# A change to a kernel

A Trainium2 kernel in Tile. Each change is traced through the code before it is run; then its result is given, and at the end why.

## The inputs

From the reference program:

~~~python
D_MODEL = 2048
BATCH = 1
SEQ = 256
DEPTH = 1
HEAD_DIM = 128
NSA_HEADS = 8
NSA_KV_HEADS = 2
CMP_LEN = 32
CMP_STRIDE = 16
CMP_HIDDEN = 2 * HEAD_DIM
SEL_BLOCK = 64
SEL_TOP_N = 16
NSA_WINDOW = 512
NSA_Q_CHUNK = 64
SWA_HEADS = 8
SWA_KV_HEADS = 2
SWA_WINDOW = 128
MOBA_HEADS = 8
MOBA_KV_HEADS = 2
MOBA_BLOCK = 256
MOBA_TOP_K = 3
MOBA_Q_CHUNK = 16
BAND_BLOCK = 128
N_BUCKETS = 32
BUCKET_MAX_DIST = 128
TOTAL_HEADS = NSA_HEADS + SWA_HEADS + MOBA_HEADS
N_BRANCHES = 3
MIX_WIDTH = NSA_HEADS * HEAD_DIM
D_FF = 4 * D_MODEL
RMS_EPS = 1e-6
NEG_INF = -1e30
FORCE_SCORE = 1e30
TINY = 1e-30
SPLIT_POINTS = tuple(int(v) for v in np.cumsum(SPLIT_SIZES)[:-1])
D_IN = sum(SPLIT_SIZES)
kernel_name = 'hybrid_nsa_swa_moba_block'
_drawn_inputs = setup_inputs
def setup_inputs(seed: int = 0) -> dict:
    key = jax.random.key(seed)
    ks = jax.random.split(key, 14)
    def nrm(k, shape, scale):
        return jax.random.normal(k, shape, jnp.float32) * scale
    out_scale = (2 * DEPTH) ** -0.5
    return {
        'x': nrm(ks[0], (BATCH, SEQ, D_MODEL), 1.0),
        'w_in': nrm(ks[1], (DEPTH, D_MODEL, D_IN), D_MODEL ** -0.5),
        'cmp_pos': nrm(ks[2], (DEPTH, 2, CMP_LEN, HEAD_DIM), 0.1),
        'cmp_w1': nrm(ks[3], (DEPTH, 2, CMP_LEN * HEAD_DIM, CMP_HIDDEN), (CMP_LEN * HEAD_DIM) ** -0.5),
        'cmp_w2': nrm(ks[4], (DEPTH, 2, CMP_HIDDEN, HEAD_DIM), CMP_HIDDEN ** -0.5),
        'swa_sinks': nrm(ks[5], (DEPTH, SWA_HEADS), 1.0),
        'w_branch': nrm(ks[6], (DEPTH, N_BRANCHES, MIX_WIDTH, D_MODEL), MIX_WIDTH ** -0.5),
        'w_out': nrm(ks[7], (DEPTH, D_MODEL, D_MODEL), D_MODEL ** -0.5 * out_scale),
        'w_mlp_in': nrm(ks[8], (DEPTH, D_MODEL, D_FF), D_MODEL ** -0.5),
        'w_mlp_out': nrm(ks[9], (DEPTH, D_FF, D_MODEL), D_FF ** -0.5 * out_scale),
        'norm_mix': 1.0 + nrm(ks[10], (DEPTH, D_MODEL), 0.02),
        'norm_mlp': 1.0 + nrm(ks[11], (DEPTH, D_MODEL), 0.02),
        'norm_final': 1.0 + nrm(ks[12], (D_MODEL,), 0.02),
        'rel_bias': nrm(ks[13], (N_BUCKETS, TOTAL_HEADS), 0.5),
    }
def setup_inputs(seed=0):
    import zlib
    import numpy as np
    out = dict(_drawn_inputs(seed))
    spreads = {}
    factors = {'cmp_pos': 5.363,
     'swa_sinks': 45.06,
     'norm_mix': 8.0,
     'norm_mlp': 10.901,
     'norm_final': 8.474}
    for name, (base, spread) in spreads.items():
        noise = np.random.default_rng([zlib.crc32(name.encode()), seed]).standard_normal(out[name].shape)
        drawn = base * np.exp(spread * noise) if base else spread * noise
        out[name] = jnp.asarray(drawn.astype(out[name].dtype))
    for name, factor in factors.items():
        out[name] = (out[name] * factor).astype(out[name].dtype)
    return out
~~~

## The kernel

This version passes the check below.

~~~python
from contextlib import ExitStack
import concourse.bass as bass
import concourse.tile as tile
from concourse import mybir
from concourse._compat import with_exitstack
from concourse.masks import make_identity
F32 = mybir.dt.float32
F32R = mybir.dt.float32r
AF = mybir.ActivationFunctionType
OP = mybir.AluOpType
AX = mybir.AxisListType
S = 256
D = 2048
KT = D // 128
FF = 8192
NEG = -1e30
TINY = 1e-30
EPS = 1e-6
SCALE = 128.0 ** -0.5
NB = 383
AHEAD = 3
RAWS = 4
AQ, AKC, AVC, AKS, AVS, AKW, AVW = 0, 1024, 1280, 1536, 1792, 2048, 2304
BQ, BK, BV = 2584, 3608, 3864
CQ, CK, CV = 4120, 5144, 5400
GATE = 5656
@with_exitstack
def hybrid_block(ctx: ExitStack, tc: tile.TileContext, x, w_in, cmp_pos, cmp_w1, cmp_w2, swa_sinks,
                 w_branch, w_out, w_mlp_in, w_mlp_out, norm_mix, norm_mlp, norm_final, rel_bias,
                 onehot, rmask, cmask, out):
    nc = tc.nc
    big = ctx.enter_context(tc.tile_pool(name="big", bufs=6))
    ring = ctx.enter_context(tc.tile_pool(name="ring", bufs=4))
    cst = ctx.enter_context(tc.tile_pool(name="cst", bufs=1))
    att = ctx.enter_context(tc.tile_pool(name="att", bufs=1))
    psum = ctx.enter_context(tc.tile_pool(name="psum", bufs=2, space=bass.MemoryType.PSUM))
    dram = ctx.enter_context(tc.tile_pool(name="dram", bufs=1, space=bass.MemoryType.DRAM))
    ctx.enter_context(tc.manual_schedule())
    def bigt(shape, dt, name):
        return big.tile(shape, dt, name=name, tag="big")
    def bank(name="bank"):
        return psum.tile([128, 512], F32, name=name, tag="at")
    def obank(name="obank"):
        return psum.tile([128, 512], F32, name=name, tag="o")
    def pair(name="pair"):
        return psum.tile([128, 2, 512], F32, name=name, tag="mm")
    steps = []
    tasks = []
    def add(src, a, b, mm, pre=None, post=None):
        steps.append((src, a, b, mm, pre, post))
    loaded = {}
    def load(j):
        src, a, b = steps[j][:3]
        loaded[j] = ring.tile([128, a, b], F32, name="raw", tag="raw", bufs=RAWS)
        nc.sync.dma_start(loaded[j], src)
    def fetch(j):
        if j not in loaded:
            load(j)
        raw = loaded.pop(j)
        a, b = steps[j][1:3]
        hi = ring.tile([128, a, b], F32R, name="hi", tag="hi")
        lo = ring.tile([128, a, b], F32R, name="lo", tag="lo")
        nc.scalar.activation(hi, raw, AF.Copy)
        nc.vector.tensor_tensor(lo, raw, hi.bitcast(F32), op=OP.subtract)
        return hi, lo
    def advance():
        while tasks:
            try:
                next(tasks[0][1])
                return
            except StopIteration:
                tasks.pop(0)
    def drain(name):
        while any(t[0] == name for t in tasks):
            advance()
    xt = bigt([128, 2, D], F32, "xt")
    def load_x(c0, c1):
        nc.sync.dma_start(xt[:, :, c0:c1], x[0, :, c0:c1].rearrange("(t p) d -> p t d", p=128))
    ident = cst.tile([128, 128], F32, name="ident")
    make_identity(nc, ident)
    mix_rows = att.tile([16, 128], F32, name="mix_rows", tag="Lc")
    nc.scalar.dma_start(mix_rows, norm_mix[0].rearrange("(a b) -> a b", b=128))
    rows = att.tile([80, 128], F32, name="rows", tag="P1l")
    nc.gpsimd.dma_start(rows[0:16, :], norm_mlp[0].rearrange("(a b) -> a b", b=128))
    nc.gpsimd.dma_start(rows[16:80, :], cmp_pos[0].rearrange("a l d -> (a l) d"))
    warm = cst.tile([128, 1], F32, name="warm")
    nc.vector.memset(warm, 0.0)
    nc.scalar.activation(warm, warm, AF.Exp)
    rb = cst.tile([32, 24], F32, name="rb")
    nc.gpsimd.dma_start(rb, rel_bias)
    oh = att.tile([32, NB], F32, name="oh", tag="P0")
    nc.gpsimd.dma_start(oh, onehot)
    rm = att.tile([24, NB], F32, name="rm", tag="hu")
    nc.gpsimd.dma_start(rm, rmask)
    cm = cst.tile([128, 2, 16], F32, name="cm")
    nc.gpsimd.dma_start(cm, cmask)
    sink = cst.tile([128, 8], F32, name="sink")
    nc.gpsimd.dma_start(sink, swa_sinks.to_broadcast([128, 8]))
    w2 = att.tile([128, 2, 2, 128], F32, name="w2", tag="P1")
    nc.gpsimd.dma_start(w2, cmp_w2[0].rearrange("s (a p) d -> p s a d", p=128))
    nhalf = cst.tile([128, 2], F32, name="nhalf")
    nc.vector.memset(nhalf, -0.5)
    ones = att.tile([128, 128], F32, name="ones", tag="Lc")
    nc.vector.memset(ones, 1.0)
    hm = cst.tile([128, 4], F32, name="hm")
    nc.vector.tensor_reduce(hm, ident.rearrange("p (h c) -> p h c", h=4), axis=AX.X, op=OP.add)
    part = cst.tile([128, 2, 4], F32, name="part")
    rs = cst.tile([128, 2], F32, name="rs")
    rsh = cst.tile([128, 2], F32, name="rsh")
    rbc = cst.tile([128, 256], F32, name="rbc")
    gains = cst.tile([128, 96], F32, name="gains")
    HT = [bigt([128, 8, 512], F32R, f"HT{i}") for i in range(2)]
    def split_scaled(tiles, k, src, g0):
        d = [tiles[(k + a) // 8][:, (k + a) % 8] for a in range(2)]
        g = [gains[:, g0 + k + a:g0 + k + a + 1] for a in range(2)]
        for a in range(2):
            nc.scalar.activation(d[a][:, 0:256], src[:, a], AF.Copy, scale=g[a])
        for a in range(2):
            nc.vector.scalar_tensor_tensor(d[a][:, 256:512], src[:, a], g[a], d[a][:, 0:256].bitcast(F32),
                                           op0=OP.mult, op1=OP.subtract)
    def gain_columns(src, c0, n):
        pc = obank("pc")
        nc.tensor.transpose(pc[:, 0:n], src, ident[0:n, 0:n])
        nc.vector.tensor_copy(gains[:, c0:c0 + n], pc[:, 0:n])
    def x_block(i):
        b = bank("xT").rearrange("p (a q) -> p a q", a=2)
        for a in range(2):
            k = 2 * i + a
            for tt in range(2):
                nc.tensor.transpose(b[:, a, tt * 128:(tt + 1) * 128], xt[:, tt, k * 128:(k + 1) * 128], ident)
        split_scaled(HT, 2 * i, b, 0)
    def first_norm():
        for _ in range(8):
            yield
        for c in range(4):
            for tt in range(2):
                squares(xt, tt, c)
            yield
        nc.vector.tensor_reduce(rs, part, axis=AX.X, op=OP.add)
        nc.vector.tensor_scalar(rs, rs, 1.0 / D, EPS, op0=OP.mult, op1=OP.add)
        nc.gpsimd.tensor_tensor(rs, rs, nhalf, op=OP.pow)
        nc.vector.tensor_scalar(rsh, rs, 0.5, None, op0=OP.mult)
        diag = att.tile([128, 2, 128], F32, name="diag", tag="L0")
        for tt in range(2):
            nc.vector.tensor_scalar(diag[:, tt], ident, rs[:, tt:tt + 1], None, op0=OP.mult)
        yield
        pr = obank("pr")
        nc.tensor.matmul(pr[:, 0:256], ones, diag.rearrange("p t q -> p (t q)"), start=True, stop=True)
        nc.vector.tensor_copy(rbc, pr[:, 0:256])
        yield
        gain_columns(rows, 16, 80)
    def bias_rows():
        pr = obank("pr")
        nc.tensor.matmul(pr[0:24, 0:NB], rb, oh, start=True, stop=True)
        nc.vector.tensor_tensor(rm, pr[0:24, 0:NB], rm, op=OP.add)
        yield
        nc.gpsimd.dma_start(scr[:, :, 0:NB], rm[:, None, :].to_broadcast([24, RB, NB]))
        load_master(0, 0)
        yield
    RB = 16
    scr = dram.tile([24, RB, 384], F32, name="scr")
    masters = {}
    def load_master(m, g):
        t = att.tile([128, 4, 256], F32, name="master")
        for a in range(128 // RB):
            nc.gpsimd.dma_start(
                t[a * RB:(a + 1) * RB],
                bass.AP(tensor=scr.tensor, offset=scr.offset + (m * 8 + g * 4) * RB * 384 + 127 - a * RB,
                        ap=[[383, RB], [RB * 384, 4], [1, 256]]))
        masters[m, g] = t
    def dmajor(w, c0, rhs, evac, kts=KT, pre=None, cuts=(0, 4, 8, 12, 16)):
        st = {}
        for k0, k1 in zip(cuts, cuts[1:]):
            src = w[k0 * 128:k1 * 128, c0:c0 + 256].rearrange("(k p) c -> p k c", p=128)
            def mm(hi, lo, k0=k0, k1=k1):
                if k0 == 0:
                    st["ps"] = pair()
                ps = st["ps"]
                for k in range(k1 - k0):
                    kt = k0 + k
                    r = rhs(kt)
                    for c in range(2):
                        cs = slice(c * 128, (c + 1) * 128)
                        if kt:
                            nc.tensor.matmul(ps[:, c, 0:256], lo[:, k, cs], r[:, 0:256],
                                             start=False, stop=False)
                        nc.tensor.matmul(ps[:, c, :], hi[:, k, cs], r, start=kt == 0, stop=kt == kts - 1)
                        if not kt:
                            nc.tensor.matmul(ps[:, c, 0:256], lo[:, k, cs], r[:, 0:256],
                                             start=False, stop=False)
            add(src, k1 - k0, 256, mm, pre if k0 == 0 else None,
                (lambda: evac(st["ps"])) if k1 == kts else None)
    def tmajor(w, c0, n, lhs, evac, kts=KT, kc=2, pre=None):
        st = {}
        for k0 in range(0, kts, kc):
            src = w[k0 * 128:(k0 + kc) * 128, c0:c0 + n].rearrange("(k p) c -> p k c", p=128)
            def mm(hi, lo, k0=k0):
                if k0 == 0:
                    st["ps"] = pair()
                ps = st["ps"]
                for k in range(kc):
                    kt = k0 + k
                    l = lhs(kt)
                    for tt in range(2):
                        o = ps[:, tt, 0:n]
                        lh = l[:, tt * 128:(tt + 1) * 128]
                        ll = l[:, 256 + tt * 128:256 + (tt + 1) * 128]
                        nc.tensor.matmul(o, lh, hi[:, k], start=kt == 0, stop=False)
                        nc.tensor.matmul(o, lh, lo[:, k], start=False, stop=False)
                        nc.tensor.matmul(o, ll, hi[:, k], start=False, stop=kt == kts - 1)
            add(src, kc, n, mm, pre if k0 == 0 else None,
                (lambda: evac(st["ps"])) if k0 + kc == kts else None)
    def hT(kt):
        return HT[kt // 8][:, kt % 8]
    def by_column(dst):
        nc.vector.tensor_tensor(dst, dst, rbc[:, None, :].to_broadcast([128, 2, 256]), op=OP.mult)
    def evac_d(dst, scaled=True):
        def f(ps):
            if scaled:
                drain("N")
            t = att.tile([128, 2, 256], F32, name="half")
            nc.scalar.activation(t, ps[:, :, 256:512], AF.Copy)
            nc.vector.tensor_tensor(dst, ps[:, :, 0:256], t, op=OP.add)
            if scaled:
                by_column(dst)
        return f
    def by_row(dst, ps, c0, n, func, scale):
        for tt in range(2):
            nc.scalar.activation(dst[:, tt], ps[:, tt, c0:c0 + n], func, scale=scale[:, tt:tt + 1])
    w = w_in[0]
    qT, kT, vt = {}, {}, {}
    def proj_q(m, c0, g):
        def pre():
            if g == 0:
                qT[m] = att.tile([128, 8, 256], F32, name="qT", bufs=2)
        def ev(ps):
            evac_d(qT[m][:, 2 * g:2 * g + 2])(ps)
        dmajor(w, c0 + g * 256, hT, ev, pre=pre)
    def proj_k(key, c0, scaled=True, **kw):
        def ev(ps):
            kT[key] = att.tile([128, 2, 256], F32, name="kv", tag="kv", bufs=4)
            evac_d(kT[key], scaled)(ps)
        dmajor(w, c0, hT, ev, **kw)
    def store_v(key, ps):
        v = vt[key] = att.tile([128, 2, 2, 256], F32R, name="vt", bufs=3)
        for tt in range(2):
            nc.scalar.activation(v[:, 0, tt], ps[:, tt, 0:256], AF.Copy, scale=rs[:, tt:tt + 1])
        for tt in range(2):
            nc.vector.scalar_tensor_tensor(v[:, 1, tt], ps[:, tt, 0:256], rs[:, tt:tt + 1],
                                           v[:, 0, tt].bitcast(F32), op0=OP.mult, op1=OP.subtract)
    def proj_v(key, c0):
        def ev(ps):
            store_v(key, ps)
        tmajor(w, c0, 256, hT, ev, kc=4)
    agate = cst.tile([128, 2, 24], F32, name="agate")
    def proj_vw():
        def ev(ps):
            store_v("w", ps)
            by_row(agate, ps, 256, 24, AF.Tanh, rsh)
            nc.vector.tensor_scalar(agate, agate, 1.0, 0.5, op0=OP.add, op1=OP.mult)
            tasks.append(("A", attn_a(0)))
            tasks.append(("A", attn_a(1)))
        tmajor(w, AVW, 280, hT, ev, kc=2)
    XF = {}
    craw = {}
    cps = {}
    kcT = cst.tile([128, 2, 32], F32, name="kcT")
    nc.vector.memset(kcT, 0.0)
    vcr = cst.tile([128, 2, 128], F32, name="vcr")
    fold = cst.tile([128, 32], F32, name="fold")
    nc.vector.tensor_reduce(fold, ident.rearrange("p (j c) -> p c j", j=4), axis=AX.X, op=OP.add)
    def build_blocks(s, key):
        if s == 0:
            XF["t"] = att.tile([128, 2, 32, 32], F32, name="xf", tag="qT", bufs=2)
            nc.vector.memset(XF["t"][:, :, :, 30:32], 0.0)
        xf = XF["t"][:, s]
        k = kT[key]
        by_column(k)
        for a in range(2):
            p = gains[:, 32 + s * 32 + a * 16:32 + s * 32 + (a + 1) * 16]
            for v in range(2):
                nc.vector.tensor_tensor(
                    xf[:, a * 16:(a + 1) * 16, v * 15:(v + 1) * 15],
                    k[:, v, a * 16:a * 16 + 240].rearrange("p (c b) -> p b c", b=16),
                    p[:, :, None].to_broadcast([128, 16, 15]), op=OP.add)
            yield
        yield
    def load_cmp(n):
        i, q = divmod(n, 4)
        if q == 0:
            craw[i] = bigt([128, 16, 256], F32, "craw")
        r0 = ((i % 2) * 16 + q * 4) * 128
        nc.sync.dma_start(craw[i][:, q * 4:(q + 1) * 4],
                          cmp_w1[0, i // 2, r0:r0 + 512, :].rearrange("(k p) c -> p k c", p=128))
    def compress(i):
        s, h = divmod(i, 2)
        if h == 0:
            drain("X%d" % s)
            cps[s] = obank("cps")
        ps = cps[s]
        for q in range(4):
            for j in range(4):
                nc.tensor.matmul(ps[j * 32:(j + 1) * 32, 0:256], XF["t"][:, s, h * 16 + q * 4 + j],
                                 craw[i][:, q * 4 + j], start=h == 0 and q == 0, stop=h == 1 and q == 3,
                                 skip_group_check=True)
        if h == 1:
            tasks.append(("C%d" % s, finish(s, ps)))
    def finish(s, ps):
        yield
        cs = att.tile([128, 256], F32, name="cs", tag="Lc")
        nc.vector.tensor_copy(cs, ps[:, 0:256])
        yield
        yield
        pt = bank("cT")
        u = pt[:, 0:60].rearrange("p (a c) -> p a c", a=2)
        for a in range(2):
            nc.tensor.matmul(u[:, a], cs[:, a * 128:(a + 1) * 128], fold[:, 0:30], start=True, stop=True)
        yield
        uu = att.tile([128, 2, 30], F32, name="uu")
        v = att.tile([128, 2, 30], F32, name="uv")
        nc.vector.tensor_copy(uu, u)
        nc.vector.tensor_tensor(v, uu, uu, op=OP.mult)
        nc.vector.tensor_tensor(v, v, uu, op=OP.mult)
        nc.vector.scalar_tensor_tensor(v, v, 0.044715, uu, op0=OP.mult, op1=OP.add)
        yield
        nc.scalar.activation(v, v, AF.Tanh, scale=0.7978845608028654)
        nc.vector.scalar_tensor_tensor(v, v, 1.0, uu, op0=OP.add, op1=OP.mult)
        if s == 0:
            nc.vector.tensor_scalar(uu, v, 0.5, None, op0=OP.mult)
            yield
            pk = bank("kc")
            for a in range(2):
                nc.tensor.matmul(pk[:, 0:30], w2[:, 0, a], uu[:, a], start=a == 0, stop=a == 1)
            yield
            nc.vector.tensor_copy(kcT[:, :, 0:15], pk[:, 0:30].rearrange("p (g c) -> p g c", g=2))
        else:
            gr = att.tile([128, 2, 2, 4, 32], F32, name="gr", tag="L1")
            nc.vector.memset(gr, 0.0)
            for a in range(2):
                for g in range(2):
                    nc.vector.tensor_scalar(gr[:, a, g, :, 0:15],
                                            v[:, a, None, g * 15:(g + 1) * 15].to_broadcast([128, 4, 15]),
                                            0.5, None, op0=OP.mult)
            yield
            pk = bank("vc")
            for g in range(2):
                for a in range(2):
                    nc.tensor.matmul(pk[:, g * 128:(g + 1) * 128], gr[:, a, g].rearrange("p h c -> p (h c)"),
                                     w2[:, 1, a], start=a == 0, stop=a == 1)
            yield
            nc.vector.tensor_copy(vcr, pk[:, 0:256].rearrange("p (g d) -> p g d", g=2))
        yield
    oT = {}
    def new_o(m):
        if m not in oT:
            oT[m] = bigt([128, 8, 512], F32R, "oT")
    def core(m, g, q, k, v, o, first, last, gate):
        M = masters[m, g]
        h0 = 4 * g
        qp = att.tile([128, 2, 4, 128], F32R, name="qp", tag="P0")
        kp = att.tile([128, 2, 256], F32R, name="kp", tag="P1")
        for p, src in ((kp, k[:, g]), (qp, q[:, h0:h0 + 4, 128:256])):
            nc.scalar.activation(p[:, 0], src, AF.Copy)
            nc.vector.tensor_tensor(p[:, 1], src, p[:, 0].bitcast(F32), op=OP.subtract)
        yield
        passes = ((0, 0), (0, 1), (1, 0))
        L1 = att.tile([128, 4, 256], F32, name="L1", tag="L1")
        L0 = att.tile([128, 4, 128], F32, name="L0", tag="L0")
        sb = []
        for i in range(2):
            b = bank("s1").rearrange("p (h k) -> p h k", h=2)
            for h in range(2):
                for n, (a, c) in enumerate(passes):
                    nc.tensor.matmul(b[:, h], qp[:, a, 2 * i + h], kp[:, c], start=n == 0, stop=n == 2)
            sb.append(b)
        yield
        for i in range(2):
            nc.vector.scalar_tensor_tensor(L1[:, 2 * i:2 * i + 2], sb[i], SCALE,
                                           M[:, 2 * i:2 * i + 2], op0=OP.mult, op1=OP.add)
        b = bank("s0").rearrange("p (h k) -> p h k", h=4)
        for h in range(4):
            nc.tensor.matmul(b[:, h], q[:, h0 + h, 0:128], k[:, g, 0:128], start=True, stop=True)
        yield
        nc.vector.scalar_tensor_tensor(L0, b, SCALE, M[:, :, 128:256], op0=OP.mult, op1=OP.add)
        if g == 0 and last:
            load_master(m, 1)
        nm = att.tile([128, 2, 4], F32, name="nm", bufs=2)
        nc.vector.tensor_reduce(nm[:, 1], L1, axis=AX.X, op=OP.max, negate=True)
        nc.vector.tensor_reduce(nm[:, 0], L0, axis=AX.X, op=OP.max, negate=True)
        sk = None
        if m == 1:
            sk = sink[:, None, h0:h0 + 4].to_broadcast([128, 2, 4])
            nc.vector.scalar_tensor_tensor(nm, sk, -1.0, nm, op0=OP.mult, op1=OP.min)
        yield
        sm = att.tile([128, 2, 4], F32, name="sm", bufs=2)
        for h in range(4):
            nc.scalar.activation(L1[:, h], L1[:, h], AF.Exp, bias=nm[:, 1, h:h + 1], accum_out=sm[:, 1, h:h + 1])
        yield
        for h in range(4):
            nc.scalar.activation(L0[:, h], L0[:, h], AF.Exp, bias=nm[:, 0, h:h + 1], accum_out=sm[:, 0, h:h + 1])
        if m == 1:
            es = att.tile([128, 2, 4], F32, name="es")
            nc.vector.tensor_tensor(es, nm, sk, op=OP.add)
            nc.scalar.activation(es, es, AF.Exp)
            nc.vector.tensor_tensor(sm, sm, es, op=OP.add)
        nc.vector.tensor_scalar(sm, sm, TINY, None, op0=OP.max)
        nc.vector.reciprocal(sm, sm)
        if gate is not None:
            nc.vector.tensor_tensor(sm, sm, gate, op=OP.mult)
        yield
        for h in range(4):
            nc.vector.tensor_scalar(L1[:, h], L1[:, h], sm[:, 1, h:h + 1], None, op0=OP.mult)
        for h in range(4):
            nc.vector.tensor_scalar(L0[:, h], L0[:, h], sm[:, 0, h:h + 1], None, op0=OP.mult)
        yield
        tb = []
        for i in range(2):
            b = bank("pt").rearrange("p (h k) -> p h k", h=4)
            for h in range(4):
                nc.tensor.transpose(b[:, h], L1[:, h, i * 128:(i + 1) * 128], ident)
            tb.append(b)
        yield
        P0 = [att.tile([128, 4, 256], F32R, name="P0", tag=t) for t in ("P0", "L1")]
        P1 = [att.tile([128, 4, 128], F32R, name="P1", tag=t) for t in ("P1", "P1l")]
        def parts_of(p, cs, src):
            nc.scalar.activation(p[0][:, :, cs], src, AF.Copy)
            nc.vector.tensor_tensor(p[1][:, :, cs], src, p[0][:, :, cs].bitcast(F32), op=OP.subtract)
        parts_of(P0, slice(128, 256), tb[0])
        parts_of(P1, slice(0, 128), tb[1])
        yield
        b = bank("pt").rearrange("p (h k) -> p h k", h=4)
        for h in range(4):
            nc.tensor.transpose(b[:, h], L0[:, h], ident)
        yield
        parts_of(P0, slice(0, 128), b)
        yield
        for i in range(2):
            ob = o[i].rearrange("p (h t) -> p h t", h=2)
            hs = slice(2 * i, 2 * i + 2)
            for n, (a, c) in enumerate(passes):
                nc.tensor.matmul(ob, v[:, a, 0, g * 128:(g + 1) * 128], P0[c][:, hs],
                                 start=first and n == 0, stop=False, skip_group_check=True)
            for n, (a, c) in enumerate(passes):
                nc.tensor.matmul(ob[:, :, 128:256], v[:, a, 1, g * 128:(g + 1) * 128], P1[c][:, hs],
                                 start=False, stop=last and n == 2, skip_group_check=True)
        yield
    def store_o(m, g, o):
        new_o(m)
        for i in range(2):
            ob = o[i].rearrange("p (h t) -> p h t", h=2)
            dst = oT[m][:, 4 * g + 2 * i:4 * g + 2 * i + 2]
            nc.scalar.activation(dst[:, :, 0:256], ob, AF.Copy)
            nc.vector.tensor_tensor(dst[:, :, 256:512], ob, dst[:, :, 0:256].bitcast(F32), op=OP.subtract)
    def attn(m, g, q, k, v):
        o = [obank(), obank()]
        yield from core(m, g, q, k, v, o, True, True, None)
        store_o(m, g, o)
        yield
    def attn_a(g):
        q, M, h0 = qT[0], masters[0, g], 4 * g
        gate = agate.rearrange("p t (h b) -> p t h b", b=3)
        o = [obank(), obank()]
        bt = bank("sct")[:, 0:256]
        for h in range(4):
            nc.tensor.matmul(bt[h * 32:(h + 1) * 32], kcT[:, g], q[:, h0 + h], start=True, stop=True)
        Lc = att.tile([128, 2, 4, 32], F32, name="Lc", tag="Lc")
        nc.gpsimd.memset(Lc, NEG)
        yield
        LT = att.tile([128, 256], F32, name="LT", tag="P0")
        nc.scalar.activation(LT, bt, AF.Copy)
        yield
        b = bank("sc")[:, 0:256]
        for t in range(2):
            nc.tensor.transpose(b[:, t * 128:(t + 1) * 128], LT[:, t * 128:(t + 1) * 128], ident)
        b = b.rearrange("p (t h c) -> p t h c", t=2, h=4)
        yield
        nc.vector.scalar_tensor_tensor(Lc[:, 1, :, 0:15], b[:, 1, :, 0:15], SCALE,
                                       M[:, :, 31:256:16], op0=OP.mult, op1=OP.add)
        nc.vector.scalar_tensor_tensor(Lc[:, 0, :, 0:7], b[:, 0, :, 0:7], SCALE,
                                       M[:, :, 159:256:16], op0=OP.mult, op1=OP.add)
        nm = att.tile([128, 2, 4], F32, name="nm", bufs=2)
        sm = att.tile([128, 2, 4], F32, name="sm", bufs=2)
        nc.vector.tensor_reduce(nm, Lc, axis=AX.X, op=OP.max)
        yield
        Lv = Lc.rearrange("p t h c -> p (t h) c")
        nc.vector.tensor_tensor(Lv, Lv, nm.rearrange("p t h -> p (t h)")[:, :, None].to_broadcast([128, 8, 32]),
                                op=OP.subtract)
        nc.scalar.activation(Lc, Lc, AF.Exp)
        yield
        for t in range(2):
            nc.vector.tensor_tensor(Lc[:, t, :, 0:16], Lc[:, t, :, 0:16],
                                    cm[:, t, None, :].to_broadcast([128, 4, 16]), op=OP.mult)
        nc.vector.memset(Lv[:, :, 16:32], 0.0)
        nc.vector.tensor_reduce(sm, Lc, axis=AX.X, op=OP.add)
        nc.vector.tensor_scalar(sm, sm, TINY, None, op0=OP.max)
        nc.vector.reciprocal(sm, sm)
        nc.vector.tensor_tensor(sm, sm, gate[:, :, h0:h0 + 4, 0], op=OP.mult)
        nc.vector.tensor_tensor(Lv, Lv, sm.rearrange("p t h -> p (t h)")[:, :, None].to_broadcast([128, 8, 32]),
                                op=OP.mult)
        yield
        b2 = bank("pc")
        for t in range(2):
            nc.tensor.transpose(b2[:, t * 128:(t + 1) * 128], Lc[:, t].rearrange("p h c -> p (h c)"), ident)
        yield
        Pc = att.tile([128, 4, 256], F32, name="Pc", tag="P0")
        for h in range(4):
            nc.scalar.activation(Pc[:, h], b2[:, 0:256], AF.Copy, scale=hm[:, h:h + 1])
        yield
        yield
        for i in range(2):
            nc.tensor.matmul(o[i].rearrange("p (h t) -> p h t", h=2), vcr[:, g], Pc[:, 2 * i:2 * i + 2],
                             start=True, stop=False, skip_group_check=True)
        yield
        yield from core(0, g, q, kT["s"], vt["s"], o, False, False, gate[:, :, h0:h0 + 4, 1])
        yield from core(0, g, q, kT["w"], vt["w"], o, False, True, gate[:, :, h0:h0 + 4, 2])
        store_o(0, g, o)
        yield
    gt = {}
    def gates(m):
        for c in range(4):
            def pre(c=c):
                if c == 0:
                    gt[m] = bigt([128, 2, D], F32, "gt")
            def ev(ps, c=c):
                by_row(gt[m][:, :, c * 512:(c + 1) * 512], ps, 0, 512, AF.Tanh, rsh)
            tmajor(w, GATE + m * D + c * 512, 512, hT, ev, pre=pre)
    mH = []
    def branch(m):
        for c in range(4):
            cs = slice(c * 512, (c + 1) * 512)
            def pre():
                drain("ABC"[m])
            def ev(ps, c=c, cs=cs):
                g = gt[m][:, :, cs]
                nc.vector.scalar_tensor_tensor(g, g, 1.0, ps, op0=OP.add, op1=OP.mult)
                if m:
                    a = gt[0][:, :, cs]
                    nc.vector.tensor_tensor(a, a, g, op=OP.add)
                if m == 2:
                    tasks.append(("M", to_dmajor(gt[0], c, mH, None)))
            tmajor(w_branch[0, m], c * 512, 512, lambda kt: oT[m][:, kt], ev, kts=8, pre=pre)
    def to_dmajor(src, c, dst, gain0):
        if not dst:
            dst += [bigt([128, 8, 512], F32R, "dmaj") for _ in range(2)]
        for i in range(2):
            b = bank("tm").rearrange("p (a t) -> p a t", a=2)
            for a in range(2):
                k = c * 4 + i * 2 + a
                for tt in range(2):
                    nc.tensor.transpose(b[:, a, tt * 128:(tt + 1) * 128],
                                        src[:, tt, k * 128:(k + 1) * 128], ident)
            k = c * 4 + i * 2
            if gain0 is None:
                d = dst[k // 8][:, k % 8:k % 8 + 2]
                nc.scalar.activation(d[:, :, 0:256], b, AF.Copy)
                nc.vector.tensor_tensor(d[:, :, 256:512], b, d[:, :, 0:256].bitcast(F32), op=OP.subtract)
            else:
                split_scaled(dst, k, b, gain0)
            yield
    acc = {}
    H2 = []
    def out_proj():
        def reload_x():
            acc["x"] = bigt([128, 2, D], F32, "acc")
            for tt in range(2):
                nc.sync.dma_start(acc["x"][:, tt], x[0, tt * 128:(tt + 1) * 128, :])
        for c in range(4):
            cs = slice(c * 512, (c + 1) * 512)
            def pre(c=c):
                if c == 0:
                    reload_x()
            def ev(ps, c=c, cs=cs):
                a = acc["x"][:, :, cs]
                nc.vector.scalar_tensor_tensor(a, ps, 0.5, a, op0=OP.mult, op1=OP.add)
                for tt in range(2):
                    squares(acc["x"], tt, c)
                tasks.append(("H", to_dmajor(acc["x"], c, H2, 16)))
                if c == 3:
                    tasks.append(("R", second_norm()))
            tmajor(w_out[0], c * 512, 512, lambda kt: mH[kt // 8][:, kt % 8], ev, pre=pre)
    def squares(src, tt, c, n=1):
        j = att.tile([128, n * 512], F32, name="junk", tag="L1" if n == 2 else "half")
        nc.scalar.activation(j, src[:, tt, c * 512:(c + n) * 512], AF.Square,
                             accum_out=part[:, tt, c:c + 1])
        if n == 2:
            nc.vector.memset(part[:, tt, c + 1:c + 2], 0.0)
    r2 = cst.tile([128, 2], F32, name="r2")
    def second_norm():
        nc.vector.tensor_reduce(r2, part, axis=AX.X, op=OP.add)
        nc.vector.tensor_scalar(r2, r2, 1.0 / D, EPS, op0=OP.mult, op1=OP.add)
        nc.vector.reciprocal(r2, r2)
        yield
    hid = {}
    parts = [(4 * i, 4) for i in range(7)] + [(28, 3), (31, 1)]
    def mlp_in(p):
        for g in range(parts[p][1]):
            def ev(ps, g=g):
                if g == 0:
                    hid[p] = bigt([128, 8, 512], F32R, "hid")
                t = att.tile([128, 2, 256], F32, name="half")
                u = att.tile([128, 2, 256], F32, name="hu", tag="hu")
                d = hid[p][:, 2 * g:2 * g + 2]
                nc.scalar.activation(t, ps[:, :, 256:512], AF.Copy)
                nc.vector.tensor_tensor(u, ps[:, :, 0:256], t, op=OP.add)
                nc.vector.scalar_tensor_tensor(u, u, 0.0, u, op0=OP.max, op1=OP.mult)
                nc.scalar.activation(d[:, :, 0:256], u, AF.Copy)
                nc.vector.tensor_tensor(d[:, :, 256:512], u, d[:, :, 0:256].bitcast(F32), op=OP.subtract)
            dmajor(w_mlp_in[0], (parts[p][0] + g) * 256, lambda kt: H2[kt // 8][:, kt % 8], ev)
    def mlp_out(p):
        for c in range(4):
            cs = slice(c * 512, (c + 1) * 512)
            def ev(ps, c=c, cs=cs):
                for tt in range(2):
                    a = acc["x"][:, tt, cs]
                    nc.vector.scalar_tensor_tensor(a, ps[:, tt], r2[:, tt:tt + 1], a, op0=OP.mult, op1=OP.add)
            tmajor(w_mlp_out[0, parts[p][0] * 256:sum(parts[p]) * 256], c * 512, 512,
                   lambda kt: hid[p][:, kt], ev, kts=2 * parts[p][1])
    fin = {}
    def mlp_last(p):
        keep = []
        r0 = parts[p][0] * 256
        def products(o, tt, c):
            hi, lo = keep[c]
            for k in range(2):
                lh = hid[p][:, k, tt * 128:(tt + 1) * 128]
                ll = hid[p][:, k, 256 + tt * 128:256 + (tt + 1) * 128]
                nc.tensor.matmul(o, lh, hi[:, k], start=k == 0, stop=False)
                nc.tensor.matmul(o, lh, lo[:, k], start=False, stop=False)
                nc.tensor.matmul(o, ll, hi[:, k], start=False, stop=k == 1)
        def add_to(o, tt, c0, c1):
            a = acc["x"][:, tt, c0 * 512:c1 * 512]
            nc.vector.scalar_tensor_tensor(a, o, r2[:, tt:tt + 1], a, op0=OP.mult, op1=OP.add)
            squares(acc["x"], tt, c0, c1 - c0)
        def second_token_tile():
            bs = [bank(), bank(), obank(), obank()]
            for c in range(4):
                products(bs[c], 1, c)
            for c in range(4):
                add_to(bs[c], 1, c, c + 1)
                if c:
                    times_gain(c - 1)
                if c == 0:
                    last_norm(0)
            times_gain(3)
            last_norm(1)
        def times_gain(c):
            cs = slice(c * 512, (c + 1) * 512)
            nc.vector.tensor_tensor(fin["o"][:, 1, cs], acc["x"][:, 1, cs], fin["g"][:, cs], op=OP.mult)
        st = {}
        for c in range(4):
            def mm(hi, lo, c=c):
                keep.append((hi, lo))
                if c % 2 == 0:
                    st["ps"] = pair()
                products(st["ps"][:, c % 2], 0, c)
                if c % 2:
                    add_to(st["ps"].rearrange("p a b -> p (a b)"), 0, c - 1, c + 1)
                    cs = slice((c - 1) * 512, (c + 1) * 512)
                    nc.gpsimd.tensor_tensor(fin["o"][:, 0, cs], acc["x"][:, 0, cs], fin["g"][:, cs], op=OP.mult)
                if c == 3:
                    second_token_tile()
            add(w_mlp_out[0, r0:r0 + 256, c * 512:(c + 1) * 512].rearrange("(k p) c -> p k c", p=128), 2, 512, mm)
    def load_nf():
        fin["g"] = bigt([128, D], F32, "nf")
        fin["o"] = bigt([128, 2, D], F32, "fin")
        nc.gpsimd.dma_start(fin["g"], norm_final.rearrange("(o d) -> o d", o=1).to_broadcast([128, D]))
    def last_norm(tt):
        s = rs[:, tt:tt + 1]
        o, a, g = fin["o"][:, tt], acc["x"][:, tt], fin["g"]
        nc.vector.tensor_reduce(s, part[:, tt], axis=AX.X, op=OP.add)
        nc.vector.tensor_scalar(s, s, 1.0 / D, EPS, op0=OP.mult, op1=OP.add)
        nc.gpsimd.tensor_tensor(s, s, nhalf[:, tt:tt + 1], op=OP.pow)
        rows = out[0, tt * 128:(tt + 1) * 128]
        if tt == 0:
            nc.scalar.activation(o[:, 0:1024], o[:, 0:1024], AF.Copy, scale=s)
            nc.sync.dma_start(rows[:, 0:1024], o[:, 0:1024])
            nc.gpsimd.tensor_tensor(o[:, 1024:2048], o[:, 1024:2048], s.to_broadcast([128, 1024]), op=OP.mult)
            nc.sync.dma_start(rows[:, 1024:2048], o[:, 1024:2048])
        else:
            nc.vector.tensor_scalar(o[:, 0:640], o[:, 0:640], s, None, op0=OP.mult)
            nc.sync.dma_start(rows[:, 0:640], o[:, 0:640])
            nc.scalar.activation(o[:, 1280:2048], o[:, 1280:2048], AF.Copy, scale=s)
            nc.vector.tensor_scalar(o[:, 640:1280], o[:, 640:1280], s, None, op0=OP.mult)
            nc.scalar.dma_start(rows[:, 1280:2048], o[:, 1280:2048])
            nc.sync.dma_start(rows[:, 640:1280], o[:, 640:1280])
    def job(f, *a, **kw):
        n = len(steps)
        f(*a, **kw)
        r = steps[n:]
        del steps[n:]
        return r
    def after(step, f):
        g = step[5]
        return step[:5] + ((lambda: (g() if g else None, f())),)
    def before(step, f):
        g = step[4]
        return step[:4] + ((lambda: (f(), g() if g else None)),) + step[5:]
    def mix(a, b):
        n = max(len(a), len(b))
        r = []
        for i in range(n):
            r += a[i:i + 1] + b[i:i + 1]
        return r
    cuts = (0, 2, 4, 8, 12, 16)
    c0, c1 = job(proj_k, "c", AKC, False, cuts=cuts), job(proj_k, "cv", AVC, False, cuts=cuts)
    c0[-1] = after(c0[-1], lambda: tasks.append(("X0", build_blocks(0, "c"))))
    c1[-1] = after(c1[-1], lambda: tasks.append(("X1", build_blocks(1, "cv"))))
    steps += mix(c0, c1)
    for i, j in enumerate((1, 2, 4, 5, 6, 7)):
        steps[j] = before(steps[j], lambda i=i: x_block(i + 2))
    proj_k("s", AKS)
    for g in range(4):
        proj_q(0, AQ, g)
    proj_v("s", AVS)
    proj_k("w", AKW)
    n = len(steps)
    proj_vw()
    for i in range(16):
        j = 9 + 2 * i
        steps[j] = before(steps[j], lambda i=i: load_cmp(i))
        if i % 4 == 3:
            steps[j + 3] = before(steps[j + 3], lambda i=i: compress(i // 4))
    steps[n - 4] = before(steps[n - 4], lambda: tasks.append(("P", bias_rows())))
    proj_k("b", BK)
    proj_v("b", BV)
    for g in range(4):
        proj_q(1, BQ, g)
    gates(0)
    g1 = job(gates, 1)
    steps += g1[:16]
    def start_attn(m, key):
        drain("ABC"[m - 1])
        load_master(m, 0)
        for g in range(2):
            tasks.append(("ABC"[m], attn(m, g, qT[m], kT[key], vt[key])))
    br = job(branch, 0)
    steps += [before(br[0], lambda: start_attn(1, "b"))] + br[1:]
    proj_k("c2", CK)
    proj_v("c2", CV)
    for g in range(4):
        proj_q(2, CQ, g)
    steps += g1[16:]
    br = job(branch, 1)
    steps += [before(br[0], lambda: start_attn(2, "c2"))] + br[1:]
    gates(2)
    branch(2)
    n = len(steps)
    out_proj()
    steps[n + 6] = before(steps[n + 6], lambda: drain("M"))
    n = len(steps)
    mlp_in(0)
    steps[n + 3] = before(steps[n + 3], lambda: drain("H"))
    for p in range(1, len(parts)):
        mlp_in(p)
        mlp_out(p - 1)
    n = len(steps)
    mlp_last(len(parts) - 1)
    steps[n - 4] = before(steps[n - 4], load_nf)
    ready = {}
    load_x(0, 256)
    load(0)
    load_x(256, 512)
    load(1)
    load_x(512, 1024)
    load(2)
    load(3)
    load_x(1024, 1536)
    load_x(1536, 2048)
    gain_columns(mix_rows, 0, 16)
    x_block(0)
    ready[0] = fetch(0)
    ready[1] = fetch(1)
    x_block(1)
    ready[2] = fetch(2)
    tasks.append(("N", first_norm()))
    late = None
    for j in range(len(steps)):
        _, _, _, mm, pre, post = steps[j]
        if pre:
            pre()
        advance()
        if late:
            late()
        for i in range(j + AHEAD, min(j + RAWS - 1, len(steps))):
            if i not in loaded and i not in ready:
                load(i)
        if j + AHEAD < len(steps):
            ready[j + AHEAD] = fetch(j + AHEAD)
        mm(*ready.pop(j))
        late = post
_INS = ['x', 'w_in', 'cmp_pos', 'cmp_w1', 'cmp_w2', 'swa_sinks', 'w_branch', 'w_out', 'w_mlp_in', 'w_mlp_out',
        'norm_mix', 'norm_mlp', 'norm_final', 'rel_bias']
def _constants():
    import math
    import numpy as np
    dist = 255 - np.arange(NB)
    n = np.maximum(dist, 0)
    ratio = np.log(np.maximum(n, 1).astype(np.float32) / 16) / math.log(128 / 16)
    bucket = np.where(n < 16, n, np.minimum(16 + (ratio * 16).astype(np.int32), 31))
    onehot = ((bucket[None, :] == np.arange(32)[:, None]) & (dist >= 0)[None, :]).astype(np.float32)
    rmask = np.where(dist < 0, NEG, 0.0)[None, :].repeat(24, 0)
    rmask[8:16, dist >= 128] = NEG
    t = np.arange(128)[:, None, None] + 128 * np.arange(2)[None, :, None]
    c = np.arange(16)[None, None, :]
    cmask = ((t >= 16 * c + 31) & (c < 15)).astype(np.float32)
    return {"onehot": onehot, "rmask": rmask.astype(np.float32), "cmask": cmask}
def kernel(**inputs):
    import numpy as np
    import concourse.bacc as bacc
    from concourse.bass_utils import run_bass_kernel_spmd
    nc = bacc.Bacc("TRN2", target_bir_lowering=False, num_devices=1)
    arrays, args = {}, []
    named = [(n, np.ascontiguousarray(inputs[n])) for n in _INS] + list(_constants().items())
    for name, a in named:
        arrays[f"in_{name}_dram"] = a
        args.append(nc.dram_tensor(f"in_{name}_dram", a.shape, mybir.dt.from_np(a.dtype), kind="ExternalInput").ap())
    args.append(nc.dram_tensor("out_0_dram", (1, S, D), F32, kind="ExternalOutput").ap())
    with tile.TileContext(nc) as tc:
        hybrid_block(tc, *args)
    r = run_bass_kernel_spmd(nc, [arrays], core_ids=[0])
    return r.results[0]["out_0_dram"]
~~~

## The check

Each version is built for the chip and then run in the instruction-level simulator with its race detector on. The run must end, and the outputs must be finite and agree with the reference within bounds. A version can fail by a data race, a semaphore race, a deadlock, NaN or inf, wrong values, a read of memory that it has not written, or a refusal by the build. The simulator fills memory that was never written with NaN and refuses most reads of bytes that still belong to an earlier tile. Tile gives a tile its slot at its first write; tiles of one tag take their slots in the order in which the code first writes them, while other ready work may be reordered; a deadlock over slots is found when the kernel is built.

## Change 1, to the kernel above

~~~diff
--- before.py
+++ after.py
@@ -591,21 +591,39 @@
         nc.vector.reciprocal(r2, r2)
         yield
     hid = {}
-    parts = [(4 * i, 4) for i in range(7)] + [(28, 3), (31, 1)]
+    parts = [(8 * i, 8) for i in range(7)] + [(56, 6)]
+    def transposed(p, u, per_step):
+        t = att.tile([128, 8, 256], F32, name="t", tag="qT", bufs=2)
+        n = 0
+        for tt in range(2):
+            for i in range(4):
+                rows = u[32 * i:32 * i + 32, tt].rearrange("p (k j c) -> p k j c", j=4, c=32)
+                for j in range(4):
+                    at = tt * 128 + 32 * i
+                    nc.vector.transpose(t[32 * j:32 * j + 32, :, at:at + 32], rows[:, :, j])
+                    n += 1
+                    if n % per_step == 0:
+                        yield
+        yield
+        for k in (0, 4):
+            v = t[:, k:k + 4]
+            nc.vector.tensor_tensor(v, v, v, op=OP.mult)
+            nc.scalar.activation(hid[p][:, k:k + 4, 0:256], v, AF.Copy)
+            nc.vector.tensor_tensor(hid[p][:, k:k + 4, 256:512], v, hid[p][:, k:k + 4, 0:256].bitcast(F32),
+                                    op=OP.subtract)
+            yield
     def mlp_in(p):
-        for g in range(parts[p][1]):
-            def ev(ps, g=g):
-                if g == 0:
+        st = {}
+        for c in range(2):
+            def ev(ps, c=c):
+                if c == 0:
+                    drain("T%d" % (p - 1))
                     hid[p] = bigt([128, 8, 512], F32R, "hid")
-                t = att.tile([128, 2, 256], F32, name="half")
-                u = att.tile([128, 2, 256], F32, name="hu", tag="hu")
-                d = hid[p][:, 2 * g:2 * g + 2]
-                nc.scalar.activation(t, ps[:, :, 256:512], AF.Copy)
-                nc.vector.tensor_tensor(u, ps[:, :, 0:256], t, op=OP.add)
-                nc.vector.scalar_tensor_tensor(u, u, 0.0, u, op0=OP.max, op1=OP.mult)
-                nc.scalar.activation(d[:, :, 0:256], u, AF.Copy)
-                nc.vector.tensor_tensor(d[:, :, 256:512], u, d[:, :, 0:256].bitcast(F32), op=OP.subtract)
-            dmajor(w_mlp_in[0], (parts[p][0] + g) * 256, lambda kt: H2[kt // 8][:, kt % 8], ev)
+                    st["u"] = att.tile([128, 2, 1024], F32, name="u", tag="qT", bufs=2)
+                nc.scalar.activation(st["u"][:, :, c * 512:(c + 1) * 512], ps, AF.Relu)
+                if c:
+                    tasks.append(("T%d" % p, transposed(p, st["u"], (4, 2, 2, 2, 2, 2, 2, 3)[p])))
+            tmajor(w_mlp_in[0], p * 1024 + c * 512, 512, lambda kt: H2[kt // 8][:, kt % 8], ev)
     def mlp_out(p):
         for c in range(4):
             cs = slice(c * 512, (c + 1) * 512)
@@ -613,17 +631,19 @@
                 for tt in range(2):
                     a = acc["x"][:, tt, cs]
                     nc.vector.scalar_tensor_tensor(a, ps[:, tt], r2[:, tt:tt + 1], a, op0=OP.mult, op1=OP.add)
-            tmajor(w_mlp_out[0, parts[p][0] * 256:sum(parts[p]) * 256], c * 512, 512,
-                   lambda kt: hid[p][:, kt], ev, kts=2 * parts[p][1])
+            def pre():
+                drain("T%d" % p)
+            tmajor(w_mlp_out[0, parts[p][0] * 128:sum(parts[p]) * 128], c * 512, 512,
+                   lambda kt: hid[p][:, kt], ev, kts=parts[p][1], pre=pre)
     fin = {}
-    def mlp_last(p):
+    def mlp_last(p, k0):
         keep = []
-        r0 = parts[p][0] * 256
+        r0 = (8 * p + k0) * 128
         def products(o, tt, c):
             hi, lo = keep[c]
             for k in range(2):
-                lh = hid[p][:, k, tt * 128:(tt + 1) * 128]
-                ll = hid[p][:, k, 256 + tt * 128:256 + (tt + 1) * 128]
+                lh = hid[p][:, k0 + k, tt * 128:(tt + 1) * 128]
+                ll = hid[p][:, k0 + k, 256 + tt * 128:256 + (tt + 1) * 128]
                 nc.tensor.matmul(o, lh, hi[:, k], start=k == 0, stop=False)
                 nc.tensor.matmul(o, lh, lo[:, k], start=False, stop=False)
                 nc.tensor.matmul(o, ll, hi[:, k], start=False, stop=k == 1)
@@ -749,12 +769,13 @@
     steps[n + 6] = before(steps[n + 6], lambda: drain("M"))
     n = len(steps)
     mlp_in(0)
-    steps[n + 3] = before(steps[n + 3], lambda: drain("H"))
+    steps[n + 6] = before(steps[n + 6], lambda: drain("H"))
     for p in range(1, len(parts)):
         mlp_in(p)
         mlp_out(p - 1)
+    mlp_out(7)
     n = len(steps)
-    mlp_last(len(parts) - 1)
+    mlp_last(7, 6)
     steps[n - 4] = before(steps[n - 4], load_nf)
     ready = {}
     load_x(0, 256)
~~~

### Trace

1. The hunks in order:
   - `parts` becomes seven `(8i, 8)` plus `(56, 6)`, counted in 128-row tiles.
   - New generator `transposed` takes `t` on tag `qT`, reads `u`, and writes `hid[p]`.
   - `mlp_in` moves from `dmajor` to two `tmajor` jobs of 512 columns, with `u` on tag `qT`. Its `half` and `hu` tiles go.
   - `mlp_out` gains a `pre` that drains `T%d`, and its rows and `kts` now count 128s.
   - `mlp_last(p, k0)` offsets `hid` and the rows.
   - The schedule moves `drain("H")` to `n + 6`, then adds `mlp_out(7)` and `mlp_last(7, 6)`.

2. Coverage of the FF axis.
   - `mlp_in(p)` takes columns `p * 1024 + c * 512`. p=0 gives 0..1023, p=3 gives 3072..4095, and p=7 gives 7168..8191. The loop runs p=1..7 after `mlp_in(0)`, so all 8192 are made.
   - `mlp_out(0)` reads rows 0..1023, `mlp_out(6)` reads 6144..7167, and `mlp_out(7)` reads 56*128=7168 to 62*128=7936 with `kts=6`.
   - `mlp_last` has `r0 = (56+6)*128 = 7936` and takes 256 rows, reading `hid[7][:, 6]` and `hid[7][:, 7]`.
   - Nothing is missed or counted twice. `kc=2` divides 16, 8 and 6.

3. The token-major product.
   - `tmajor` takes `l` of width 512 from `H2`, with hi in 0:256 and lo in 256:512, which is what `split_scaled` wrote.
   - The output is `ps[:, tt, 0:512]`, one 2 KiB bank per tt. The first matmul of each bank has `start=True` and the last one `stop=True`.
   - Pair slots are 2×2 banks, plus 2 for `at` and 2 for `o`: 8 banks, as before.
   - The raw, hi and lo tiles are [128,2,512], 4 KiB, the same as [128,4,256].

4. Evacuation: `nc.scalar.activation(st["u"][:, :, c*512:(c+1)*512], ps, AF.Relu)`. The shapes are [128,2,512] on both sides, PSUM read to SBUF fp32. c=0 and c=1 together write all 1024 columns for both tt. The Trainium skill's ScalarE page says relu is in every table set. Relu followed by squaring equals the removed `max(u,0)*u`.

5. Does the transpose put each element in its place? For tt, i, j, the input is `rows[:, :, j]`, 32 tokens × 8 × 32.
   - Input element (q,k,c) is u of token tt*128+32i+q, feature 128k+32j+c.
   - VectorE transposes 32×32 blocks independently, as the Trainium skill's VectorE page states. Eight blocks stream along the free dimension, so output (c,k,q) lands at `t[32j+c, k, tt*128+32i+q]`.
   - First trip (0,0,0): feature 128k+c goes to partition c, columns 0..31. Middle (0,2,1): partitions 32..63, columns 64..95. Last (1,3,3): partitions 96..127, columns 224..255.
   - That is the layout `hid[p][:, k, token]` with feature 128k+partition, matching weight row k*128+p. All 128 partitions × 8 × 256 columns are covered by 32 calls.

6. Is that instruction legal?
   - Both sides are fp32 SBUF, shape [32,8,32], with partitions from dim 0 only. Starts are at 0/32/64/96, and the inner step is 1 with block steps of 128 and 256 elements.
   - Input and output quadrants differ when i≠j. The hang condition needs two SBUF tensor inputs in different quadrants, and this has one input. The held rule only delays it.
   - The following `tensor_tensor(v, v, v)` has both inputs starting at partition 0.
   - Whether the builder takes a three-dimensional pattern or fp32 here is not stated by the Trainium skill. The printed lines show no conflict with the block rule, but some doubt remains.

7. Slots of tag `qT`, bufs=2, 8192 bytes each. `u` is 2*1024*4 = 8192 and `t` is 8*256*4 = 8192, equal to the old `qT`.
   - Earlier tenants are XF, qT[0], qT[1] and qT[2]. The last is read in the C tasks, drained by `branch(2)`'s `pre`. Both slots are releasable by `u0` and `t0`.
   - First writes then go u0, t0, u1, t1 and so on. `u1` is first written in `ev` c=0 after `drain("T0")`, so every read of u0 and t0 is already in the program.
   - `t1` starts only when T1 runs, after u1 is filled, and t0 has no outstanding later reader. The same holds for u7/t7 behind `drain("T6")`.
   - Each of these slot waits looks backward in the order written, so no slot cycle forms.

8. Do the generators finish before their readers?
   - T0 is appended at step 0 of `mlp_in(1)`, after that step's `advance`. per_step 4 gives 8+1+2=11 yields. `ev` c=0 runs at step 8 and forces the rest.
   - T1 is appended at step 0 of `mlp_out(0)` and has 16+1+2=19 yields. 16+8 steps pass before `drain("T1")`.
   - T7 has per_step 3, so 10+1+2=13 yields, with the remaining two transposes done before the `yield` that follows the loops. `mlp_out(7)` starts 16 steps later and drains it anyway.
   - `mlp_out(0)`'s `pre` comes before its first `mm` and drains T0. The drain calls sit in `pre` or `late`, never inside a running generator, so none re-enters `next`. For p=0 the name `T-1` matches nothing.

9. `drain("H")` moved from n+3 to n+6: is H2 read too early?
   - Step s of the first `tmajor` reads kt 2s and 2s+1. Step 6 reads 12 and 13, the first k of H c=3, and the drain precedes it.
   - Steps 4 and 5 read k 8..11 from H c=2, appended eight steps before H c=3, and it needs two advances. H c=3 is appended at step n and runs at n+1 and n+2.
   - `second_norm` follows in the queue at n+3, long before `mlp_out(0)` reads `r2`. That read is backed by program order.

10. `hid` and the big pool, bufs=6.
    - `hid[p]` is created in `ev` c=0 but first written at the end of T(p). Its three statements per half cover columns 0:256 and 256:512 for k 0..3 and 4..7, so all is written.
    - Live at the peak are at most acc, H2 twice, hid[p-1] and hid[p]: five.
    - At `load_nf`, four steps before `mlp_last`, hid[6] has no reader left. The live tiles are acc, hid[7], nf and fin: four, enough.
    - The last four hi/lo pairs fit the four ring slots: pair n+3 is fetched at step n, after the mm of n-1.

11. Removed users: `half` still serves `evac_d` and `squares`, and `hu` still serves `rm` alone at 383*4=1532 bytes. No wait went with them that another read needed. The new DVE work reads `u` written by ACT, and ACT reads `t` written by DVE. Both are tile accesses, so dependencies are generated for them.

12. Weighing: indices, slots, drains and banks all close. The riskiest new access is the cross-quadrant write to `t[32 * j:32 * j + 32, :, at:at + 32]`. The 32×32 block rule together with the `(k j c)` split of `rows` closes its values. The residue is a builder limit on that transpose's pattern. The forecast is a pass.

Verdict before the run: it passes the check (chance of passing: 86 in 100).

### Result

The version passed the check. It also gave the right result on a Trainium2 chip.

## Why change 1 passed

A near version deadlocked:

~~~text
DeadlockException: Deadlock detected!
Tile u_7376 (needed by I-7377, InstActivation from kernel.py::622) is waiting for a slot of tag 'qT' of pool 'att' (bufs=2); all of that tag's slots are held by t_7224, u_7057.
Tile raw_7462 (needed by I-7463, InstDMACopy from kernel.py::55) is waiting for a slot of tag 'raw' (without tag= or offset=, a tile's tag is its name) of pool 'ring' (bufs=4); all of that tag's slots are held by raw_7378, raw_7400, raw_7421, raw_7441.
If the tiles on a line above must be live at the same time, raise bufs= for their tag or give some of them another tag.
  line 838, in kernel: with tile.TileContext(nc) as tc:
~~~

From that version to this one:

~~~diff
--- before.py
+++ after.py
@@ -618,9 +618,10 @@
             def ev(ps, c=c):
                 if c == 0:
+                    drain("T%d" % (p - 1))
                     hid[p] = bigt([128, 8, 512], F32R, "hid")
                     st["u"] = att.tile([128, 2, 1024], F32, name="u", tag="qT", bufs=2)
                 nc.scalar.activation(st["u"][:, :, c * 512:(c + 1) * 512], ps, AF.Relu)
                 if c:
-                    tasks.append(("T%d" % p, transposed(p, st["u"], 3 if p in (0, 7) else 2)))
+                    tasks.append(("T%d" % p, transposed(p, st["u"], (4, 2, 2, 2, 2, 2, 2, 3)[p])))
             tmajor(w_mlp_in[0], p * 1024 + c * 512, 512, lambda kt: H2[kt // 8][:, kt % 8], ev)
     def mlp_out(p):
~~~

The tightest place is tag `qT` with `bufs=2`, at the first write of `u` for p=1. T0 is appended in the `late` call of step 0 of `mlp_in(1)`, after that step's `advance()`. The first `ev` of `mlp_in(1)` runs in step 8, so T0 gets only eight advances before it.

In the near version, three transposes per advance put 24 of T0's 32 ahead of that `ev`. Its Relu into `u` (likely p=1) then needed a slot while `u` and `t` of p=0 held both. The eight transposes left, still to read the old `u`, come later in the written order, which `tc.manual_schedule()` keeps on each engine: they stand behind a `lo` subtract whose `hi` copy stands behind that Relu, so neither slot could be released. The message names this: `u_7376`, needed by an InstActivation, with the slots held by `t_7224, u_7057`. The `raw` line is likely a knock-on through the stalled steps.

Now `drain("T%d" % (p - 1))` writes all of T0 before the new `u`. The rate of 4 also puts all 32 transposes in the eight advances; whether either edit alone suffices is not run. For p=1 to 6, 24 advances precede the next `u` against 19 yields, so those were not tight. That a slot is taken at first write comes from the stated check; since other ready work may be reordered, what decides is that the kernel's `tc.manual_schedule()` keeps each engine in the written order.

The trace in hindsight. The forecast was right. Step 7 decided it, with step 8's count: 8+1+2=11 yields for T0 against eight advances, the rest forced by the drain in `ev`. Step 12 named the cross-quadrant transpose as the riskiest access, while the near version broke at the `qT` slots, which step 7 had closed by the right line. The result settles the doubt left open in step 6: the build takes the fp32 transpose with its three-dimensional pattern. The chip run gave the right result with it too.

To carry over. When a deferred generator holds tiles of a two-slot tag, count the advances it gets before the next first write of that tag, above all at the first trip where fewer steps lie between. Then find the drain that puts its remaining reads ahead of that write.
